# A change to a kernel

A Trainium2 kernel in raw Bass for eight cores. Each change is traced through the code before it is run; then its result is given, and at the end why.

## The inputs

From the reference program:

~~~python
D_MODEL = 1024
BATCH = 16
SEQ = 256
DEPTH = 1
DEC_BATCH = 8
DEC_SEQ = 1024
GRID_W = 64
CHUNK = 64
EPS = 1e-6
N_MOD = 9
D_FF = 2816
GLA_HEADS = 4
GLA_DK = 128
GLA_DV = 256
GLA_LOWRANK = 16
GLA_TAU = 16.0
GLA_QK = GLA_HEADS * GLA_DK
GLA_V = GLA_HEADS * GLA_DV
SSD_HEADS = 16
SSD_HEAD_DIM = 64
SSD_GROUPS = 2
SSD_STATE = 128
SSD_INNER = SSD_HEADS * SSD_HEAD_DIM
SSD_BC = SSD_GROUPS * SSD_STATE
SSD_CONV_DIM = SSD_INNER + 2 * SSD_BC
CONV_K = 3
D_MIX = GLA_V + SSD_INNER
IN_SIZES = (GLA_QK, GLA_QK, GLA_V, GLA_V, GLA_LOWRANK, GLA_LOWRANK,
            SSD_INNER, SSD_CONV_DIM, SSD_HEADS, SSD_HEADS)
N_IN = sum(IN_SIZES)
def setup_inputs(seed: int = 0) -> dict:
    key = jax.random.key(seed)
    ks = jax.random.split(key, 32)
    f32 = jnp.float32
    nrm = lambda k, shape, scale: jax.random.normal(k, shape, f32) * scale
    dt0 = jnp.exp(jax.random.uniform(ks[20], (DEPTH, 2, SSD_HEADS), f32,
                                     math.log(1e-3), math.log(1e-1)))
    return {
        'x_prompt': nrm(ks[0], (BATCH, SEQ, D_MODEL), 1.0),
        'x_sample': nrm(ks[1], (DEC_BATCH, DEC_SEQ, D_MODEL), 1.0),
        'state_gla': nrm(ks[2], (DEC_BATCH, DEPTH, 2, GLA_HEADS, GLA_DK, GLA_DV), 1.0),
        'state_ssd': nrm(ks[3], (DEC_BATCH, DEPTH, 2, SSD_HEADS, SSD_HEAD_DIM, SSD_STATE), 0.1),
        'c': nrm(ks[4], (DEC_BATCH, D_MODEL), 1.0),
        'c_ctx': nrm(ks[5], (D_MODEL,), 1.0),
        'norm_ffn1': 1.0 + nrm(ks[6], (DEPTH, D_MODEL), 0.02),
        'norm_mix': 1.0 + nrm(ks[7], (DEPTH, D_MODEL), 0.02),
        'norm_ffn2': 1.0 + nrm(ks[8], (DEPTH, D_MODEL), 0.02),
        'w_mod': nrm(ks[9], (DEPTH, D_MODEL, N_MOD * D_MODEL), 0.5 * D_MODEL ** -0.5),
        'b_mod': nrm(ks[10], (DEPTH, N_MOD * D_MODEL), 0.02),
        'ffn1_w_in': nrm(ks[11], (DEPTH, D_MODEL, 2 * D_FF), D_MODEL ** -0.5),
        'ffn1_w_out': nrm(ks[12], (DEPTH, D_FF, D_MODEL), D_FF ** -0.5),
        'ffn2_w_in': nrm(ks[13], (DEPTH, D_MODEL, 2 * D_FF), D_MODEL ** -0.5),
        'ffn2_w_out': nrm(ks[14], (DEPTH, D_FF, D_MODEL), D_FF ** -0.5),
        'w_in': nrm(ks[15], (DEPTH, D_MODEL, N_IN), D_MODEL ** -0.5),
        'gla_w_a2': nrm(ks[16], (DEPTH, 2, GLA_LOWRANK, GLA_QK), GLA_LOWRANK ** -0.5),
        'gla_b_a': nrm(ks[17], (DEPTH, 2, GLA_QK), 0.1),
        'gla_norm_w': 1.0 + nrm(ks[18], (DEPTH, GLA_DV), 0.02),
        'conv_w': nrm(ks[19], (DEPTH, CONV_K, CONV_K, SSD_CONV_DIM), 1.0 / CONV_K),
        'conv_b': nrm(ks[21], (DEPTH, SSD_CONV_DIM), 0.02),
        'dt_bias': dt0 + jnp.log(-jnp.expm1(-dt0)),
        'a_log': jnp.log(jax.random.uniform(ks[22], (DEPTH, 2, SSD_HEADS), f32, 1.0, 16.0)),
        'd_skip': 1.0 + nrm(ks[23], (DEPTH, SSD_HEADS), 0.1),
        'ssd_norm_w': 1.0 + nrm(ks[24], (DEPTH, SSD_INNER), 0.02),
        'w_out': nrm(ks[25], (DEPTH, D_MIX, D_MODEL), D_MIX ** -0.5),
        'final_norm': 1.0 + nrm(ks[26], (D_MODEL,), 0.02),
    }
~~~

## The kernel

This version passes the check below. Parts that the changes do not touch are left out, as marked.

~~~python
import contextlib
import numpy as np
import concourse.bass as bass
import concourse.mybir as mybir
from concourse.bass_utils import run_bass_kernel_spmd
F32 = mybir.dt.float32
BF16 = mybir.dt.bfloat16
AF = mybir.ActivationFunctionType
ALU = mybir.AluOpType
D = 1024
TOK = 1536
NCH = 12
# ... lines 13 to 30 left out
    def inc(self, name, *key):
        return self._up(1, name, key)
    def dma(self, name, *key):
        return self._up(16, name, key)
    def at(self, name, *key):
        value = self.table[(name,) + key] if self.table else 1
        return self._sem(name), value
class Banks:
# ... lines 39 to 45 left out
    def take(self, b, kind, *key):
        before = self.last.get(b)
        self.last[b] = (kind,) + key
        self.noted[(kind,) + key] = b
        if before is None:
            return []
        name = self.freed[before[0]]
        sem, value = self.sig.at(name, *before[1:])
        if self.known.get(name, 0) >= value:
            return []
        self.known[name] = value
        return [(sem, value)]
    def ap(self, b):
        return self.ps[:, b * 512:(b + 1) * 512]
    def of(self, kind, *key):
        return self.ap(self.table[(kind,) + key] if self.table else 0)
# ... lines 62 to 64 left out
    def take(self, nelem, dt, align=512):
        self.off = (self.off + align - 1) // align * align
        o = self.base + self.off
        self.off += nelem * _esize(dt)
        assert self.off <= self.size, (self.off, self.size)
        return view(self.sb, o, nelem, dt)
# ... lines 71 to 92 left out
def program(table):
    nc = bass.Bass("TRN2", target_bir_lowering=False)
    def din(name, shape):
        return nc.dram_tensor(name, list(shape), F32, kind="ExternalInput").ap()
    def dout(name, shape):
        return nc.dram_tensor(name, list(shape), F32, kind="ExternalOutput").ap()
# ... lines 99 to 122 left out
    with contextlib.ExitStack() as es:
        sb = es.enter_context(nc.sbuf_tensor("SB", [128, SB_BYTES // 4], F32))
        ps = es.enter_context(nc.psum_tensor("PS", [128, 4096], F32))
        sig = Signals(nc, es, table.get("signals", {}))
        at, inc, dma = sig.at, sig.inc, sig.dma
        banks = Banks(ps, sig, table.get("banks", {}), {
# ... lines 129 to 132 left out
            "rec": "Srec", "str": "Sst", "bb": "eL", "yin": "yadd", "byf": "t1", "byb": "t2",
            "bz": "zs", "yt0": "yT0", "yt1": "yT1", "yo0": "yst0", "yo1": "yst1"})
# ... lines 135 to 150 left out
        for i in range(NSLOT):
            A.off = (A.off + 511) // 512 * 512
            slot_off.append(A.off)
# ... lines 154 to 162 left out
        ARENA = SB_BYTES - arena0
        BC_BYTES = 9 * 512
# ... lines 165 to 181 left out
            def take(self, key, until):
                i = self.turn % NSLOT
                self.turn += 1
                before, self.until[i] = self.until[i], until
                self.noted[key] = i
                return i, ([at(*before)] if before else [])
# ... lines 188 to 193 left out
        MA = Room(sb, arena0, ARENA - BC_BYTES)
# ... lines 195 to 208 left out
        class Mix:
            def __init__(self, w, T0, NT, seqs, v, is2d):
                self.w, self.T0, self.NT, self.seqs, self.v, self.is2d = w, T0, NT, seqs, v, is2d
# ... lines 212 to 214 left out
                self.PADN = 1188 if is2d else 516
                self.taps = [(ky, kx) for ky in range(3) for kx in range(3)] if is2d else [(1, kx) for kx in range(3)]
# ... lines 217 to 219 left out
                MM = Room(sb, o_mm, 20480) if is2d else Room(sb, arena0 + ARENA - BC_BYTES - 20480, 20480)
                MA.size = ARENA - BC_BYTES - (0 if is2d else 20480)
# ... lines 222 to 229 left out
                for b in range(2):
                    MA.off = (MA.off + 511) // 512 * 512
                    o_set.append(MA.off)
                    self.vtok.append(c3(256))
                    self.rs.append(c3(256))
                    self.qi.append([c3(128), c3(128)])
                    self.kit.append([c3(128), c3(128)])
# ... lines 237 to 239 left out
                self.lh = [c4v(MA.take(512, BF16)) for _ in range(3 if is2d else 2)]
                self.ll = [c4v(MA.take(512, BF16)) for _ in range(3 if is2d else 2)]
                if not is2d:
                    self.z_own = MA.take(1024, F32)
                self.Sst_store = [c3(256) for _ in range(2)]
                if is2d:
# ... lines 246 to 249 left out
                else:
                    self.qT, self.kT = [MA.take(512, BF16)], [MA.take(512, BF16)]
                    self.ki = [[c4v(MA.take(512, BF16))] for _ in range(2)]
                    self.Sg = [[MA.take(256, F32) for _ in range(2)] for _ in seqs]
                f3 = lambda n, f: MM.take(n, F32).rearrange("p (c f) -> p c f", f=f)
                self.T_l = [f3(512, 128) for _ in range(2)]
                self.T_Eq = [f3(512, 128) for _ in range(2)]
                self.T_Ek = [f3(512, 128) for _ in range(2)]
                self.comb = [MM.take(NCK * 128, BF16).rearrange("p (c f) -> p c f", f=128) for _ in range(2)]
                self.T_og = [MM.take(512, BF16).rearrange("p (c f) -> p c f", f=256) for _ in range(2)]
                self.T_og.append(cst[:, 384:640].bitcast(BF16).rearrange("p (c f) -> p c f", f=256))
                self.T_gjunk = [MM.take(256, BF16) for _ in range(2)]
                self.ends = [MM.take(4 * NCK, F32, 64).rearrange("p (d c j) -> p d c j", d=2, j=2) for _ in range(2)]
                self.wst = [MM.take(2 * NCK, F32, 64).rearrange("p (d c) -> p d c", d=2) for _ in range(2)]
                self.T_sq = [MM.take(8, F32, 32) for _ in range(4)]
                MA.off = o_set[0]
                self.padv = MA.take(6 * self.PADN, BF16).rearrange("p (j t) -> p j t", j=6)
                assert MA.off <= o_set[1]
                MA.off = o_set[1]
                self.xcBC = MA.take(2 * NT, BF16).rearrange("p (j t) -> p j t", j=2)
                self.x_tok = c3(512)
                self.B_tok = c3(128)
                self.T_junk = MA.take(512, BF16)
                if is2d:
                    self.ssacc = MA.take(2 * NCK, F32, 256)
                assert MA.off <= o_oT
                MA.off = o_oT
                self.yz = [c3(512) for _ in range(2)]
                MA.off = o_front
                self.xcX = MA.take(4 * NT, BF16).rearrange("p (j t) -> p j t", j=4)
                MM.off = 0
                self.Ss = [[MM.take(512, F32) for _ in range(2)] for _ in seqs]
                self.SM = MM.take(2 * 4 * NCK * 8, F32).rearrange("p (d k c h) -> p d k c h", d=2, k=4, c=NCK)
                MM_ph = MM.off
                self.diag = [MM.take(9 * 128, BF16).rearrange("p (t f) -> p t f", t=9) for _ in range(2)]
                MM.off = MM_ph
                self.T_eL = [MM.take(512, F32).rearrange("p (h t) -> p h t", h=4) for _ in range(2)]
                self.T_scr = [MM.take(512, BF16).rearrange("p (h t) -> p h t", h=4) for _ in range(2)]
                self.T_xw = [[MM.take(512, BF16) for _ in range(2)] for _ in seqs]
                if not is2d:
                    self.ssacc = MM.take(2 * NCK, F32, 256)
                MA.off = o_set[0]
                self.Sstore = [c3(512) for _ in range(2)]
# ... lines 293 to 301 stand in the diff
                MA.off = o_set[1]
                self.sst = MA.take(NCK, F32, 256)
                self.rsd = MA.take(NCK, F32, 256)
                self.T_yn = [MA.take(512, BF16) for _ in range(2)]
                if is2d:
                    self.NS = 14
                    self.gate_s = {0: [(0, 0)], 1: [(1, 0)], 2: [(0, 1)], 3: [(1, 1)]}
                    self.qk_s = {0: [("q", 0)], 1: [("k", 0)], 2: [("q", 1)], 3: [("k", 1)]}
                    self.d1_s = {2: [(0, 0)], 3: [(1, 0)], 4: [(0, 1)], 5: [(1, 1)]}
                    self.vr_s = {4: [0], 6: [1], 7: [2], 8: [3], 9: [4], 10: [5], 11: [6], 12: [7]}
                    self.rs_s = {7: [0, 1], 8: [2], 9: [3], 10: [4], 11: [5], 12: [6], 13: [7]}
                    self.kt_s = {8: [0], 9: [1]}
                    self.chain_s = {0: [0, 1], 1: [2, 3], 2: [4, 5], 3: [6, 7]}
                    self.po_s = {4: [0], 5: [1, 2], 6: [3]}
                    self.xc_s = {s: [divmod(s, 2)] for s in range(12)}
                else:
                    self.NS = 8
                    self.gate_s = {0: [(0, 0), (1, 0)]}
                    self.qk_s = {0: [("q", 0)], 1: [("k", 0)]}
                    self.d1_s = {2: [(0, 0), (1, 0)]}
                    self.vr_s = {2: [0], 4: [1], 5: [2], 6: [3]}
                    self.rs_s = {4: [0], 5: [1], 6: [2], 7: [3]}
                    self.kt_s = {5: [0]}
                    self.chain_s = {0: [0], 1: [1]}
                    self.po_s = {2: [0], 3: [1]}
                    self.xc_s = {s: [(s, 0)] for s in range(6)}
                self.units = [(c, d, half) for c in range(NCK) for d in range(2) for half in range(2)]
            def tok(self, tl):
                return slice(self.T0 + tl * 512, self.T0 + (tl + 1) * 512)
            def chunk(self, c):
                return slice(self.T0 + c * 128, self.T0 + (c + 1) * 128)
            def ssd_weights(self, g, j):
                if j < 4:
                    return slots.of(("X", self.w, g), 8, 512)[:, :, j * 128:(j + 1) * 128]
                return slots.of(("BC", self.w, g), 8, 256)[:, :, (j - 4) * 128:(j - 3) * 128]
            def xc(self, j):
                return self.xcX[:, j, :] if j < 4 else self.xcBC[:, j - 4, :]
            def conv_channel(self, g, j):
                return (g * 4 + j) if j < 4 else (8 + g if j == 4 else 10 + g)
            def pad_at(self, j, tl, dy=0, dx=0):
                if self.is2d:
                    pv = self.padv[:, j, :].rearrange("p (r w) -> p r w", r=18)
                    return pv[:, 8 * tl + 1 + dy:8 * tl + 9 + dy, 1 + dx:65 + dx]
                pv = self.padv[:, j, :].rearrange("p (s w) -> p s w", s=2)
                return pv[:, :, 1 + dx:257 + dx]
            def rows(self, a):
                return a.rearrange("p (r w) -> p r w", r=(8 if self.is2d else 2))
# ... lines 349 to 351 left out
            def zs(self, g, c):
                own = self.NCK // 2
                if c >= own:
                    if self.is2d:
                        return hT[:, 2 * (c - own):2 * (c - own) + 2, 0:512].bitcast(F32)
                    z = self.z_own[:, 512 * (c - own):512 * (c - own + 1)]
                elif c > 0:
                    z = self.yz[g][:, 2 * c:2 * c + 2, :].rearrange("p c f -> p (c f)").bitcast(F32)
                else:
                    z = cst[:, 640:1152]
                return z.rearrange("p (j f) -> p j f", j=2)
# ... lines 363 to 372 left out
            def out_slot(self, c):
                return max(4 * c + 3, self.nstep - 1 + 2 * c)
            def carried(self, c):
                return [d for d in (1, 0) if not self.first(d, c)]
            def at_slot(self, ui, after):
                return [c for c in range(self.NCK) if self.out_slot(c) + after == ui]
# ... lines 379 to 383 left out
        f256 = lambda a: a.rearrange("p (c f) -> p c f", f=256)
# ... lines 385 to 394 left out
        def pe_prog(e):
            def begin(kind, *key, bank=None):
                b = banks.next() if bank is None else bank
                for w in banks.take(b, kind, *key):
# ... lines 399 to 419 left out
            def ffn(i):
                for b, jj, t in FF_IN:
# ... lines 422 to 426 left out
                    for kind, c0 in (("g", jj * 128), ("u", 256 + jj * 128)):
                        bk = begin(kind, i, b, jj, t)
                        acc(bk, [(sv[:, k, c0:c0 + 128], hT[:, k, t * 512:(t + 1) * 512]) for k in range(8)]) \
                            .then_inc(*inc("f_" + kind, i, b, jj, t))
# ... lines 431 to 498 left out
            def begin_front(kind, *key):
                return begin(kind, *key, bank=3 + banks.next(5))
            def gla_front(M, h, s):
# ... lines 502 to 509 left out
                for kind, tl in M.qk_s.get(s, ()):
# ... lines 511 to 513 left out
                    c0 = 0 if kind == "q" else 128
                    bk = begin_front(kind, w, h, tl)
                    acc(bk, [(sA[:, k, c0:c0 + 128], hT[:, k, M.tok(tl)]) for k in range(8)]) \
                        .then_inc(*inc("f_" + kind, w, h, tl))
# ... lines 518 to 530 left out
                for c4 in M.kt_s.get(s, ()):
# ... lines 532 to 537 left out
                    for d, kind in ((0, "cF"), (1, "cB")):
                        bk = begin_front(kind, w, h, c4)
# ... lines 540 to 542 left out
                        ins.then_inc(*inc("f_" + kind, w, h, c4))
            def gla_back(M, h, s):
# ... lines 545 to 558 left out
                for c2 in M.po_s.get(s, ()):
                    if c2 == 0:
                        e.wait_ge(*at("Sgst", w, h, nseq - 1, 1, M.nstep - 1))
                    po3 = f256(begin("po", w, h, c2, bank=c2 % 3))
                    for cc in range(2):
                        c = c2 * 2 + cc
                        pairs = [(M.comb[b][:, c, :], M.vtok[b][:, c, :])]
                        for d in range(2):
                            if not M.first(d, c):
                                pairs.append((M.qi[b][d][:, c, :], M.Sst_store[d][:, c, :]))
# ... lines 569 to 593 left out
            def ssd(M, g):
# ... lines 595 to 633 left out
                def st_A(u):
                    c, d, half = u
                    c0 = d * 16 + 8 * g + 4 * half
                    bb = begin("bb", w, g, u, bank=M.units.index(u) % 2)
# ... lines 638 to 645 left out
                def from_states(c):
                    gc = slice(c * 128, (c + 1) * 128)
                    for d in M.carried(c):
                        kind = ("byf", "byb")[d]
                        e.wait_ge(*at("Sst", w, g, d, c))
                        e.matmul(begin(kind, w, g, c, bank=next_misc()), CT[:, gc], M.Sstore[d][:, c, :],
                                 start=True, stop=True).then_inc(*inc("f_" + kind, w, g, c))
# ... lines 653 to 673 left out
                st_A(M.units[0])
                st_A(M.units[1])
                for ui, u in enumerate(M.units):
                    c, d, half = u
                    if ui < M.nstep:
                        states_across(ui)
                        recur(ui)
                    if ui + 2 < len(M.units):
                        st_A(M.units[ui + 2])
                    if ui % 4 == 0:
                        yin = begin("yin", w, g, c, bank=4 + c % 3)
                    e.wait_ge(*at("scr", w, g, u))
                    for h4 in range(4):
                        hh = half * 4 + h4
                        ins = e.matmul(yin[:, hh * 64:(hh + 1) * 64], M.T_scr[ui % 2][:, h4, :],
# ... lines 689 to 698 left out
                    for c_ in M.at_slot(ui, 0):
# ... lines 700 to 767 left out
        def act_prog(e):
# ... lines 769 to 799 left out
            def gla_front(M, h, s):
# ... lines 801 to 810 left out
                for kind, tl in M.qk_s.get(s - 1, ()):
                    e.wait_ge(*at("f_" + kind, w, h, tl))
                    dst, sc = (M.qT, 128.0 ** -0.5) if kind == "q" else (M.kT, 1.0)
                    e.activation(dst[tl], banks.of(kind, w, h, tl), AF.Copy, scale=sc).then_inc(*inc(kind + "T", w, h, tl))
# ... lines 815 to 825 left out
            def gla_back(M, h, s):
# ... lines 827 to 840 left out
                for c2 in M.po_s.get(s - 1, ()):
                    po3, sq = f256(banks.of("po", w, h, c2)), M.T_sq[c2]
# ... lines 843 to 863 left out
                for d in range(2):
                    bk = banks.of("cum", M.w, g, d)
                    e.wait_ge(*at("ncum", M.w, g, d))
                    e.activation(M.SM[:, d, 1], f8(bk[:, 0:n8]), AF.Exp)
                    e.activation(M.SM[:, d, 2], f8(bk[:, n8:2 * n8]), AF.Exp).then_inc(*inc("wend", M.w, g, d))
                    for r in range(2):
                        ins = e.activation(M.SM[64 * r:64 * r + 64, d, 3, :, 0:4],
                                           f8(bk[64 * r:64 * r + 64, 2 * n8:3 * n8])[:, :, r:8:2], AF.Exp)
                    ins.then_inc(*inc("cumS", M.w, g, d))
            def ssd(M, g):
                w, NCK, NTL = M.w, M.NCK, M.NTL
                if g > 0:
                    ssd_cum(M, g)
                    ssd_pad(M, g, [(j, tl) for j in range(6) for tl in range(NTL)])
                for j in range(6):
                    ci = M.conv_channel(g, j)
                    for tl in range(NTL):
                        e.wait_ge(*at("f_cv", w, g, j, tl))
                        e.activation(M.xc(j)[:, tl * 512:(tl + 1) * 512], banks.of("cv", w, g, j, tl), AF.Silu,
                                     bias=colsB[:, 108 + ci:109 + ci]).then_inc(*inc("xc", w, g, j, tl))
                for c in range(NCK):
                    e.wait_ge(*at("f_bz", w, g, c))
                    e.activation(M.zs(g, c), f256(banks.of("bz", w, g, c)), AF.Silu).then_inc(*inc("zs", w, g, c))
                    if c % 2 == 1:
                        e.wait_ge(*at("f_xt1", w, g, c))
                        e.copy(M.x_tok[:, c, :], banks.of("xt1", w, g, c).bitcast(BF16)[:, 0:512]) \
                            .then_inc(*inc("xtok1", w, g, c))
                for c4 in range(NCK // 4):
                    e.wait_ge(*at("f_cb", w, g, c4))
                    e.copy(M.CB[:, c4 * 4:c4 * 4 + 4, :], f128(banks.of("cb", w, g, c4))).then_inc(*inc("CB", w, g, c4))
                def exps(ui, u):
                    c, d, half = u
                    e.wait_ge(*at("f_bb", w, g, u))
                    if ui >= 2:
                        e.wait_ge(*at("scr", w, g, M.units[ui - 2]))
                    for h4 in range(4):
                        hh = half * 4 + h4
                        ins = e.activation(M.T_eL[ui % 2][:, h4, :], banks.of("bb", w, g, u)[:, h4 * 128:(h4 + 1) * 128],
                                           AF.Exp, bias=M.SM[:, d, 0, c, hh:hh + 1])
                    ins.then_inc(*inc("eL", w, g, u))
                def store_states(i):
                    for si, d, c, on in M.steps(i):
# ... lines 906 to 917 stand in the diff
                        o = g * NCK + c
                        e.activation(M.T_junk, M.yz[g][:, c, :], AF.Square, accum_out=M.ssacc[:, o:o + 1]) \
                            .then_inc(*inc("ssq", w, g, c))
            e.wait_ge(*at("cols"))
            e.activation(scT, cols[:, 72:88], AF.Silu).then_inc(*inc("scT"))
            def x_tile(t):
                for c in range(4 * t, 4 * t + 4):
                    e.wait_ge(*at("f_x1", c))
                    e.copy(xT[:, 4:8, c * 128:(c + 1) * 128],
                           banks.of("x1", c).rearrange("p (k t) -> p k t", k=4)).then_inc(*inc("xT1", c))
            x_tile(0)
            norm_squares(0, 0, sq8)
            x_tile(1)
            norm_rstd(0, 0)
            norm_squares(0, 1, sq8)
            x_tile(2)
            norm_rstd(0, 1)
            norm_squares(0, 2, sq8)
            norm_rstd(0, 2)
            e.wait_ge(*at("bcT", 3))
            e.activation(a_bc, a_bc, AF.Exp).then_inc(*inc("aexp"))
            e.wait_ge(*at("derived", 0))
            for t in range(3):
                norm_apply(0, t)
            ffn(0)
            for t in range(3):
                norm_mod(1, t)
            for M in MIX:
                w = M.w
                e.wait_ge(*at("dt_raw", w))
                e.activation(M.dt, M.dt, AF.Exp).then_inc(*inc("dt_e", w))
                e.wait_ge(*at("dt_e", w))
                e.activation(M.dt, M.dt, AF.Ln, bias=1.0).then_inc(*inc("dt", w))
                e.wait_ge(*at("dtmax", w))
                e.activation(M.dta, M.dta, AF.Ln).then_inc(*inc("lndt", w))
                for h in range(5):
                    if h == 4:
                        ssd_cum(M, 0)
                    for s in range(M.NS + 1):
                        if h > 0:
                            gla_back(M, h - 1, s)
                        if h < 4:
                            gla_front(M, h, s)
# ... lines 961 to 998 left out
        def dve_prog(e):
            def mod_add(hb):
                e.wait_ge(*at("f_mod", hb))
                e.tensor_tensor(modT[:, hb * 4:hb * 4 + 4, :],
                                banks.of("mod", hb)[:, 0:8].rearrange("p (j v) -> p j v", v=2),
                                cols[:, hb * 4:hb * 4 + 4].unsqueeze(2).to_broadcast([128, 4, 2]), ALU.add) \
                    .then_inc(*inc("modT", hb))
            def mod_derived(i, hb):
                e.wait_ge(*at("modT", hb))
                nw = cols[:, 88 + 8 * i:96 + 8 * i].unsqueeze(2).to_broadcast([128, 8, 2])
                e.scalar_tensor_tensor(sclT[:, i], modT[:, (3 * i + 1) * 8:(3 * i + 2) * 8, :], 1.0, nw, ALU.add, ALU.mult) \
                    .then_inc(*inc("derived", i))
            def mod_gate(i, hb):
                e.wait_ge(*at("modT", hb))
                e.tensor_scalar(gatT[:, i], modT[:, (3 * i + 2) * 8:(3 * i + 3) * 8, :], 0.5 if i != 1 else 1.0, None,
                                ALU.mult).then_inc(*inc("gate", i))
            def norm_scale(i, t):
                e.wait_ge(*at("rstd", i, t))
                for k in range(8):
# ... lines 1018 to 1020 left out
                    e.tensor_tensor(tmp_of(i, n), xT[:, k, t * 512:(t + 1) * 512], rstd_of(i, t), ALU.mult) \
                        .then_inc(*inc("tm", i, t, k))
            def residual(key, i, m, v, t0, t):
                xs = xT[:, m, t0 + t * 512:t0 + (t + 1) * 512]
                e.wait_ge(*at("f_o", *key))
                e.scalar_tensor_tensor(xs, banks.of("o", *key), gatT[:, i, m, v:v + 1], xs, ALU.mult, ALU.add) \
                    .then_inc(*inc("xres", *key))
            def ffn(i):
                for n, (b, jj, t) in enumerate(FF_IN):
                    e.wait_ge(*at("sgt", i, b, jj, t))
                    e.wait_ge(*at("f_u", i, b, jj, t))
                    e.tensor_tensor(actT[:, 2 * b + jj, t * 512:(t + 1) * 512], tmp[n % 3],
                                    banks.of("u", i, b, jj, t), ALU.mult).then_inc(*inc("actT", i, b, jj, t))
# ... lines 1034 to 1074 left out
            def gla_front(M, h, s):
# ... lines 1076 to 1089 left out
                for d, c4 in M.d1_s.get(s - 1, ()):
# ... lines 1091 to 1097 left out
                    e.tensor_tensor(qi[d][:, cs, :], qT, Eq, ALU.mult).then_inc(*inc("qi0", w, h, d, c4))
                    e.wait_ge(*at("Ek", w, h, d, c4))
                    e.tensor_tensor(ki, kT, Ek, ALU.mult).then_inc(*inc("ki0", w, h, d, c4))
# ... lines 1101 to 1104 left out
                    if c4 == NC4 - 1:
                        NCK = M.NCK
                        e.wait_ge(*at("ki", w, h, d, c4))
                        if d == 0:
                            e.tensor_tensor(wst[:, 0, 1:NCK], ends[:, 0, 1:NCK, 0], ends[:, 0, 0:NCK - 1, 1], ALU.mult) \
                                .then_inc(*inc("wst", w, h, d))
                        else:
                            e.tensor_tensor(wst[:, 1, 0:NCK - 1], ends[:, 1, 0:NCK - 1, 1], ends[:, 1, 1:NCK, 0], ALU.mult) \
                                .then_inc(*inc("wst", w, h, d))
                for c4 in M.kt_s.get(s - 1, ()):
# ... lines 1115 to 1120 left out
                    e.tensor_tensor(comb[:, cs, :], f128(banks.of("cF", w, h, c4)),
                                    tri2b.unsqueeze(1).to_broadcast([128, 4, 128]), ALU.mult).then_inc(*inc("cF", w, h, c4))
# ... lines 1123 to 1126 left out
            def gla_back(M, h, s):
                w, b = M.w, h % 2
                for i in M.chain_s.get(s, ()):
                    for si, d, c, on in M.steps(i):
# ... lines 1131 to 1139 left out
                        else:
                            scale = M.egref(M.ends[b], d, c) if i == 0 else M.wst[b][:, d, c:c + 1]
                            e.wait_ge(*at("Sgst", w, h, si, d, i))
                            e.scalar_tensor_tensor(S, S, scale, kv, ALU.mult, ALU.add).then_inc(*inc("Sg", w, h, si, d, i))
                        if i == M.nstep - 1 and M.seqs[si][2] is not None:
                            e.wait_ge(*at("Sg", w, h, si, d, i))
                            e.tensor_scalar(S, S, M.dlast(M.ends[b], d, c), None, ALU.mult).then_inc(*inc("Sfin", w, h, si, d))
                for c2 in M.po_s.get(s - 2, ()):
                    po3, sq = f256(banks.of("po", w, h, c2)), M.T_sq[c2]
# ... lines 1149 to 1153 left out
                    for cc in range(2):
                        ins = e.scalar_tensor_tensor(M.T_og[c2 % 3][:, cc, :], po3[:, cc, :], sq[:, 4 + cc:5 + cc],
                                                     M.rs[b][:, c2 * 2 + cc, :], ALU.mult, ALU.mult)
                    ins.then_inc(*inc("og", w, h, c2))
            def ssd_border(M, g):
                if M.is2d:
# ... lines 1160 to 1165 left out
            def ssd_diag(M, g, j):
# ... lines 1167 to 1170 left out
                e.tensor_tensor(M.diag[j % 2][:, 0:nt, :], identB.unsqueeze(1).to_broadcast([128, nt, 128]),
                                colsB[:, o:o + (nt - 1) * 12 + 1:12].unsqueeze(2).to_broadcast([128, nt, 128]), ALU.mult) \
                    .then_inc(*inc("diag", M.w, g, j))
            def ssd_cum(M, g):
                n8 = M.NCK * 8
                for d in range(2):
# ... lines 1177 to 1179 left out
                    e.scalar_tensor_tensor(M.SM[:, d, 0], f8(banks.of("cum", M.w, g, d)[:, 0:n8]), -1.0, M.dta[:, :, cl],
                                           ALU.mult, ALU.add).then_inc(*inc("ncum", M.w, g, d))
                    e.wait_ge(*at("wend", M.w, g, d))
                    e.tensor_tensor(M.SM[:, d, 2], M.SM[:, d, 2], M.dt[:, :, cl], ALU.mult).then_inc(*inc("wdt", M.w, g, d))
            def ssd(M, g):
                w, NCK, NTL = M.w, M.NCK, M.NTL
                if g > 0:
                    ssd_cum(M, g)
                    e.wait_ge(*at("ssq", w, g - 1, NCK - 1))
                    ssd_border(M, g)
                    ssd_diag(M, g, 0)
                    ssd_diag(M, g, 1)
                for j in range(2, 6):
                    ssd_diag(M, g, j)
                for c in range(0, NCK, 2):
                    e.wait_ge(*at("f_xt0", w, g, c))
                    e.tensor_copy(M.x_tok[:, c, :], banks.of("xt0", w, g, c).bitcast(BF16)[:, 0:512]) \
                        .then_inc(*inc("xtok0", w, g, c))
                for c4 in range(NCK // 4):
                    e.wait_ge(*at("f_bt", w, g, c4))
                    e.tensor_copy(M.B_tok[:, c4 * 4:c4 * 4 + 4, :],
                                  f128(banks.of("bt", w, g, c4).bitcast(BF16)[:, 0:512])).then_inc(*inc("btok", w, g, c4))
                e.tensor_tensor(M.dskD[:, 0], identB.unsqueeze(1).to_broadcast([128, 4, 128]),
                                dskH[:, 4 * g:4 * g + 4].unsqueeze(2).to_broadcast([128, 4, 128]), ALU.mult)
                e.tensor_tensor(M.dskD[:, 1], identB.unsqueeze(1).to_broadcast([128, 4, 128]),
                                dskL[:, 4 * g:4 * g + 4].unsqueeze(2).to_broadcast([128, 4, 128]), ALU.mult) \
                    .then_inc(*inc("dskD", w, g))
                for si, (cs, init, oidx) in enumerate(M.seqs):
                    for d in range(2):
                        if init == "zero":
                            if g > 0:
                                e.wait_ge(*at("nss", w, g - 1, len(M.seqs) - 1, 1, 3))
                            e.memset(M.Ss[si][d], 0.0).then_inc(*inc("Szero", w, g, si, d))
                def recur(i):
                    for si, d, c, on in M.steps(i):
                        if on:
                            if M.first(d, c):
                                e.wait_ge(*at("Szero", w, g, si, d))
                            else:
                                e.wait_ge(*at("f_str", w, g, d, c))
                            e.wait_ge(*at("f_rec", w, g, si, d, i))
                            for q in range(4):
                                S = M.Ss[si][d][:, q * 128:(q + 1) * 128]
                                ins = e.scalar_tensor_tensor(S, S, M.SM[:, d, 3, c, q:q + 1],
                                                             banks.of("rec", w, g, si, d, i)[:, q * 128:(q + 1) * 128],
                                                             ALU.mult, ALU.add)
# ... lines 1226 to 1234 stand in the diff
                    e.wait_ge(*at(("t1", "t2")[d], w, g, c))
# ... lines 1236 to 1243 stand in the diff
                    e.wait_ge(*at("zs", w, g, c))
                    e.tensor_tensor(f256(M.yz[g][:, c, :]), f256(t), M.zs(g, c), ALU.mult).then_inc(*inc("yz", w, g, c))
                e.wait_ge(*at("wdt", w, g, 1))
                e.wait_ge(*at("xtok0", w, g, NCK - 2))
                e.wait_ge(*at("cumS", w, g, 1))
                e.wait_ge(*at("xtok1", w, g, NCK - 1))
                for ui in range(len(M.units) + 4):
                    if ui < len(M.units):
                        u = M.units[ui]
                        c, d, half = u
                        if ui % 16 == 0:
                            e.wait_ge(*at("CB", w, g, c // 4))
                        e.wait_ge(*at("eL", w, g, u))
                        if ui >= 2:
                            e.wait_ge(*at("f_scr", w, g, M.units[ui - 2]))
                        e.tensor_tensor(M.T_scr[ui % 2], M.T_eL[ui % 2], M.CB[:, c, :].unsqueeze(1).to_broadcast([128, 4, 128]),
                                        ALU.mult).then_inc(*inc("scr", w, g, u))
                    if ui < M.nstep:
# ... lines 1262 to 1269 stand in the diff
                e.tensor_tensor(M.sst, M.ssacc[:, 0:NCK], M.ssacc[:, NCK:2 * NCK], ALU.add).then_inc(*inc("sst", w))
                e.wait_ge(*at("rsd", w))
                for c in range(NCK):
                    for g in range(2):
                        if c > 0:
                            e.wait_ge(*at("f_yt%d" % g, w, c - 1))
                        e.scalar_tensor_tensor(M.T_yn[g], M.yz[g][:, c, :], M.rsd[:, c:c + 1],
                                               snw_bc[:, g * 512:(g + 1) * 512], ALU.mult, ALU.mult).then_inc(*inc("yn", w, c, g))
                        if g == 0:
                            e.wait_ge(*at("f_yt0", w, c))
                            e.tensor_copy(M.yT[:, 0:4, c * 128:(c + 1) * 128],
                                          banks.of("yt0", w, c).bitcast(BF16)[:, 0:512].rearrange("p (j t) -> p j t", j=4)) \
                                .then_inc(*inc("yT0", w, c))
                if w == 1:
                    norm_scale(2, 0)
                outproj_ssd(M)
            e.wait_ge(*at("consts", 2))
            e.tensor_copy(cstb, cst)
            e.wait_ge(*at("f_rt"))
            bk = banks.of("rt")
            e.tensor_copy(cols[:, 0:120], bk[:, 0:120])
            e.tensor_copy(cols[:, 120:240], bk[:, 128:248]).then_inc(*inc("cols"))
            e.wait_ge(*at("cols"))
            def x_tile(t):
                for c in range(4 * t, 4 * t + 4):
                    e.wait_ge(*at("f_x0", c))
                    e.tensor_copy(xT[:, 0:4, c * 128:(c + 1) * 128],
                                  banks.of("x0", c).rearrange("p (k t) -> p k t", k=4)).then_inc(*inc("xT0", c))
            for n, (lo, hi) in enumerate(((0, 256), (256, 768), (768, 1280), (1280, 1360))):
                e.wait_ge(*at("f_row", n))
                dst = gnw_bc if n == 0 else bcT[:, lo - 256:hi - 256]
                e.tensor_copy(dst, banks.of("row", n)[:, 0:hi - lo]).then_inc(*inc("bcT", n))
            e.wait_ge(*at("bcT", 3))
            for r in range(2):
                ins = e.tensor_copy(dskF[64 * r:64 * r + 64, :], dsk_bc[64 * r:64 * r + 64, r:16:2])
            ins.then_inc(*inc("dsk", 0))
            e.wait_ge(*at("dsk", 0))
            e.tensor_copy(dskH, dskF).then_inc(*inc("dsk", 1))
            e.wait_ge(*at("dsk", 1))
            e.tensor_tensor(dskL, dskF, dskH, ALU.subtract).then_inc(*inc("dsk", 2))
            x_tile(0)
            x_tile(1)
# ... lines 1312 to 1314 left out
            e.tensor_scalar(a_bc, a_bc, -1.0, None, ALU.mult).then_inc(*inc("a_bc"))
# ... lines 1316 to 1323 left out
            for M in MIX:
# ... lines 1325 to 1336 left out
                e.tensor_tensor(M.dt, banks.of("dtp", w)[:, 0:NCK * 32].rearrange("p (c h) -> p c h", h=32), c32(dtb_bc),
                                ALU.add).then_inc(*inc("dt_raw", w))
                e.wait_ge(*at("dt", w))
                e.tensor_tensor(M.dta, M.dt, c32(a_bc), ALU.mult).then_inc(*inc("dta", w))
# ... lines 1341 to 1348 left out
                        ssd_cum(M, 0)
                        ssd_border(M, 0)
                    for s in range(M.NS + 1):
                        if h > 0:
                            gla_back(M, h - 1, s)
                        if h < 4:
                            gla_front(M, h, s)
                e.wait_ge(*at("f_ot", w, 3, NCK // 2 - 1))
                ssd_diag(M, 0, 0)
                ssd_diag(M, 0, 1)
                outproj_gla(M)
                for g in range(2):
                    ssd(M, g)
                ssd_out(M)
            norm_scale(2, 2)
            ffn(2)
            final_stage(2)
        def pool_prog(e):
            def load(key, k, pieces, until):
                i, waits = slots.take(key, until)
                for w in waits:
                    e.wait_ge(*w)
                ncol = sum(p.shape[1] for p in pieces)
                sv = view(sb, slot_off[i], k * ncol, BF16).rearrange("p (k c) -> p k c", k=k)
                o = 0
                for p in pieces:
                    n = p.shape[1]
                    e.dma_start(out=sv[:, :, o:o + n], in_=p.rearrange("(k p) c -> p k c", p=128)) \
                        .then_inc(*dma("slot%d" % i, key))
                    o += n
            def mod(hb):
                load(("mod", hb), 8, [w_mod[:, hb * 512:(hb + 1) * 512]], ("f_mod", hb))
            def ffn(i):
                wi, wo = f_in[i], f_out[i]
                for b in range(11):
                    load(("in", i, b), 8, [wi[:, b * 256:(b + 1) * 256], wi[:, DFF + b * 256:DFF + (b + 1) * 256]],
                         ("f_u", i, b, 1, 2))
                    if mod_after_in(i, b):
                        mod(mod_after_in(i, b))
                for m in range(8):
                    load(("out", i, m), 22, [wo[:, m * 128:(m + 1) * 128]], ("f_o", i, m, 2))
                    if mod_after_out(i, m):
# ... lines 1391 to 1396 stand in the diff
                            if i > 0:
                                e.wait_ge(*at("f_rec", w, g, si, d, i - 1))
                            e.tensor_tensor(v3(M.T_xw[si][d]), v3(M.x_tok[:, c, :]), bc3(M.SM[:, d, 2, c, :]), ALU.mult) \
                                .then_inc(*inc("xw", w, g, si, d, i))
                e.wait_ge(*at("wdt", w, g, 1))
                e.wait_ge(*at("xtok0", w, g, NCK - 2))
                e.wait_ge(*at("xtok1", w, g, NCK - 1))
# ... lines 1404 to 1409 stand in the diff
                    load(("wo", M.w, part, blk), nk, [w_out[row0:row0 + nk * 128, blk * ncol:(blk + 1) * ncol]],
                         ("f_o", 1, M.w, part, (blk + 1) * (ncol // 128) - 1, M.NTL - 1))
            def gate_weight(M, h):
                for c4 in range(M.NCK // 4):
                    e.wait_ge(*at("rs", M.w, h, c4 * 4 + 3))
                    r4 = M.rs[h % 2][:, c4 * 4:c4 * 4 + 4, :]
                    ins = e.tensor_tensor(r4, r4, gnw_bc.unsqueeze(1).to_broadcast([128, 4, 256]), ALU.mult)
                ins.then_inc(*inc("rsw", M.w, h))
            for hb in range(4):
                mod(hb)
            e.wait_ge(*at("bcT", 3))
            e.wait_ge(*at("bcT", 0))
            for d in range(2):
                e.dma_start(out=wa2[32 * d:32 * d + 16, :], in_=w_a2[d]).then_inc(*dma("wa2", 2 * d))
                e.dma_start(out=wa2[32 * d + 16:32 * d + 17, :], in_=b_a[d:d + 1, :]).then_inc(*dma("wa2", 2 * d + 1))
            ffn(0)
            for M in MIX:
                w, NCK, NTL = M.w, M.NCK, M.NTL
                load(("lr", w), 8, [w_in[:, 3072:3104], w_in[:, 5664:5696]], ("f_dtp", w))
                def ssd_loads(g):
                    load(("X", w, g), 8, [w_in[:, 4128 + g * 512:4128 + (g + 1) * 512]], ("f_xc", w, g, 3, NTL - 1))
                    load(("BC", w, g), 8, [w_in[:, 5152 + g * 128:5152 + (g + 1) * 128],
                                           w_in[:, 5408 + g * 128:5408 + (g + 1) * 128]], ("f_xc", w, g, 5, NTL - 1))
                def gla_loads(h):
                    load(("A", w, h), 8, [w_in[:, h * 128:(h + 1) * 128], w_in[:, 512 + h * 128:512 + (h + 1) * 128]],
                         ("f_k", w, h, NTL - 1))
                    load(("B", w, h), 8, [w_in[:, 1024 + h * 256:1024 + (h + 1) * 256],
                                          w_in[:, 2048 + h * 256:2048 + (h + 1) * 256]], ("f_vr", w, h, NCK - 1))
                gla_loads(0)
                gla_loads(1)
                for h in range(4):
                    gate_weight(M, h)
                    if h < 2:
                        gla_loads(h + 2)
                    elif h == 2:
                        ssd_loads(0)
                    else:
                        wout(M, 0, 0, 8)
                for g in range(2):
                    if g == 1:
                        ssd_loads(1)
                    load(("Z", w, g), 8, [w_in[:, 3104 + g * 512:3104 + (g + 1) * 512]], ("f_bz", w, g, NCK - 1))
# ... lines 1452 to 1455 left out
        def sp_prog(e):
# ... lines 1457 to 1463 left out
            for M in MIX:
                w = M.w
                for h in range(4):
                    for si, (cs, init, oidx) in enumerate(M.seqs):
                        for d in range(2):
                            if init == "load":
                                e.wait_ge(*(at("Sgst", w, h - 1, si, 1, M.nstep - 1) if h else at("yz", 0, 1, 0)))
# ... lines 1471 to 1511 left out
def make_in_maps(inputs):
# ... lines 1513 to 1530 left out
    for i in range(8):
# ... lines 1532 to 1547 left out
        maps.append(m)
# ... lines 1549 to 1569 left out
~~~

## The check

Each version is built for the chip and then run in the instruction-level simulator with its race detector on. The run must end, and the outputs must be finite and agree with the reference within bounds. A version can fail by a data race, a semaphore race, a deadlock, NaN or inf, wrong values, a read of memory that it has not written, or a refusal by the build. The simulator fills memory that was never written with NaN and refuses most reads of bytes that still belong to an earlier tile. The race detector takes semaphore waits and drains, with what follows from them, as order. Queue order serves between TensorE's matmuls and transposes, except in the row-tile case below; on another engine it does not order a compute instruction's write after an earlier compute instruction's read, whatever the distance. It also counts as data races, when nothing orders them, two engines on one PSUM bank and 32-partition quadrant, reads included; two matmuls from different row tiles of one tiling mode into one bank and quadrant; and two Pool instructions in which different Q7 cores both read or both write the same 16 partitions, the cores being counted from each operand's start partition. A wait on an engine's compute instruction covers its earlier compute instructions. Most reads of SBUF or PSUM bytes last written under another tensor's name are refused, padding included.

## Change 1, to the kernel above

~~~diff
--- before.py
+++ after.py
@@ -293,9 +293,10 @@
                 assert MA.off <= o_set[1]
                 MA.off = o_front + 8 * 1024
                 self.CB = c3(128, F32)
-                self.T_t1 = MA.take(512, F32)
                 spare = MM if is2d else MA
+                self.T_t1 = [MA.take(512, F32)]
                 self.T_t2 = spare.take(512, F32)
+                self.T_t1.append(MM.take(512, F32) if is2d else self.T_t2)
                 self.dskD = spare.take(2 * 4 * 128, BF16).rearrange("p (n j f) -> p n j f", n=2, j=4)
                 MA.off = o_set[0]
                 self.yT = MA.take(8 * NT, BF16).rearrange("p (j t) -> p j t", j=8)
@@ -906,12 +907,12 @@
                         if i > 0 or M.seqs[si][1] == "load":
                             e.wait_ge(*at("f_str", w, g, d, c))
                             e.copy(M.Sstore[d][:, c, :], banks.of("str", w, g, d, c)).then_inc(*inc("Sst", w, g, d, c))
-                for ui in range(len(M.units) + 4):
+                for ui in range(len(M.units) + 5):
                     if ui < len(M.units):
                         exps(ui, M.units[ui])
                     if ui < M.nstep:
                         store_states(ui)
-                    for c in M.at_slot(ui, 4):
+                    for c in M.at_slot(ui, 5):
                         e.wait_ge(*at("yz", w, g, c))
                         if c > 0:
                             e.wait_ge(*at("ssq", w, g, c - 1))
@@ -1226,9 +1227,15 @@
                             ins.then_inc(*inc("Srec", w, g, si, d, i))
                 def combine(c):
                     for d in M.carried(c):
-                        out, kind = ((M.T_t1, "byf"), (M.T_t2, "byb"))[d]
-                        if c > 0:
-                            e.wait_ge(*at("yz", w, g, c - 1))
+                        kind = ("byf", "byb")[d]
+                        if len(M.carried(c)) > 1 and d == 1:
+                            out = M.T_t2
+                            if c > 0:
+                                e.wait_ge(*at("tsum", w, g, c - 1))
+                        else:
+                            out = M.T_t1[c % 2]
+                            if c > 1:
+                                e.wait_ge(*at("yz", w, g, c - 2))
                         e.wait_ge(*at("f_" + kind, w, g, c))
                         e.tensor_tensor(v3(out), v3(banks.of(kind, w, g, c)), bc3(M.SM[:, d, 1, c, :]), ALU.mult) \
                             .then_inc(*inc(("t1", "t2")[d], w, g, c))
@@ -1236,8 +1243,10 @@
                     e.wait_ge(*at("f_scr", w, g, (c, 1, 1)))
                     e.tensor_tensor(out, out, banks.of("yin", w, g, c), ALU.add).then_inc(*inc("yadd", w, g, c))
                 def gated(c):
-                    t = (M.T_t1, M.T_t2)[M.carried(c)[-1]]
+                    t = M.T_t1[c % 2]
                     e.wait_ge(*at("yadd", w, g, c))
+                    if c == NCK - 1:
+                        e.wait_ge(*at("yz", w, g, c - 1))
                     if len(M.carried(c)) > 1:
                         e.tensor_tensor(t, t, M.T_t2, ALU.add).then_inc(*inc("tsum", w, g, c))
                         e.wait_ge(*at("tsum", w, g, c))
@@ -1262,8 +1271,8 @@
                         recur(ui)
                     for c in M.at_slot(ui, 1):
                         combine(c)
-                    for c in M.at_slot(ui, 2):
-                        gated(c)
+                    if ui == M.out_slot(NCK - 1) + 2:
+                        gated(NCK - 1)
             def ssd_out(M):
                 w, NCK = M.w, M.NCK
                 e.wait_ge(*at("ssq", w, 1, NCK - 1))
@@ -1391,6 +1400,15 @@
                         mod(mod_after_out(i, m))
             def ssd(M, g):
                 w, NCK = M.w, M.NCK
+                def gated(c):
+                    t = M.T_t1[c % 2]
+                    e.wait_ge(*at("yadd", w, g, c))
+                    if c == 0:
+                        e.wait_ge(*at("zs", w, g, NCK - 1))
+                    if len(M.carried(c)) > 1:
+                        e.tensor_tensor(t, t, M.T_t2, ALU.add).then_inc(*inc("tsum", w, g, c))
+                        e.wait_ge(*at("tsum", w, g, c))
+                    e.tensor_tensor(f256(M.yz[g][:, c, :]), f256(t), M.zs(g, c), ALU.mult).then_inc(*inc("yz", w, g, c))
                 def weighted_x(i):
                     for si, d, c, on in M.steps(i):
                         if on:
@@ -1404,6 +1422,8 @@
                 e.wait_ge(*at("btok", w, g, NCK // 4 - 1))
                 for i in range(M.nstep):
                     weighted_x(i)
+                for c in range(NCK - 1):
+                    gated(c)
             def wout(M, part, row0, nk):
                 ncol = 512 if nk > 2 else 1024
                 for blk in range(1024 // ncol):
~~~

### Trace

1. The diff, hunk by hunk.
 - Buffers: `T_t1` becomes a list. Entry 1 is a new `MM.take(512, F32)` when `is2d`, otherwise the same bytes as `T_t2`.
 - ACT: the square of chunk c moves from `at_slot(ui, 4)` to `at_slot(ui, 5)`, and the loop is one trip longer.
 - DVE `combine`: picks `T_t1[c % 2]` or `T_t2`, and waits on `tsum` of c-1 or `yz` of c-2 in place of `yz` of c-1.
 - DVE `gated`: uses `T_t1[c % 2]` and adds a `yz` wait for the last chunk.
 - DVE loop: only `gated(NCK - 1)` is left there.
 - Pool: a new `gated` for c = 0..NCK-2, after all `weighted_x` trips. It increments `tsum` and `yz`.

2. Shapes. TOK = 1536 splits into a 512-token part with NCK = 4 and a 1024-token part with NCK = 8. The SP line `at("yz", 0, 1, 0)`, used before the h = 0 state load, points to w = 0 as the short part, run first. The short part has two sequences of two chunks, and `"zero"` appears as an init, so each chunk most plausibly carries one direction there (the lines of `first` are left out). The long part loads its states and most plausibly carries both.

3. Do the buffers of `combine` and `gated` agree? With both directions, `carried` gives d = 1 and then d = 0. The final `out` is `T_t1[c % 2]`, the `t1` wait matches it, and `yadd` lands there. `gated` adds `T_t2` to the same buffer. With one direction, `out` is `T_t1[c % 2]` for either d, and `T_t2` is only an alias of entry 1. This closes.

4. Reuse of `T_t1`. `combine(2)` rewrites entry 0 after `at("yz", w, g, 0)`, and `combine(3)` rewrites entry 1 after `yz` of 1. `T_t2` is rewritten after `tsum` of c-1, which reads it. At c = 0 of g = 1, DVE has already waited on `ssq` of the last chunk of g = 0 and so on its `yz`. The memory order closes, provided those `yz` values mean what their keys say.

5. Space and legality. In the long part MM grows by 2048 bytes. MM's limit there is 20480 bytes, and with one sequence its takes up to `dskD` come to just that. The Pool operands `t`, `M.T_t2`, `M.zs` and `yz[g]` are SBUF. The PSUM reads stay on DVE in `combine`, which fits the Trainium skill's PSUM page, by which GpSimd cannot touch PSUM.

6. ACT timing. `out_slot(c)` for NCK = 4 and nstep = 2 is max(4c+3, 1+2c) = 3, 7, 11, 15. The units number 16, the last square falls at ui = 20, and `range(16 + 5)` ends at 20. For NCK = 8 the last slot is 31, and 31 + 5 = 36 is the last of 37 trips. DVE runs `range(len(M.units) + 4)` and needs 15 + 2 = 17, or 33. Both close.

7. Which instructions now increment `yz`? Pool does `inc("yz", w, g, c)` for c = 0..NCK-2, and DVE does it for NCK-1. The helpers read `inc(self, name, *key)`, returning `self._up(1, name, key)`, and `at` returns `self._sem(name), value`. The semaphore goes by name alone, and no engine is passed. The value is one number per key from a table. The body of `_up` is left out. The printed interface gives it only an amount, a name and a key, which suits a running count per name in the order in which the engine programs are traced. The printed code names apart what two engines share: `xtok0` on DVE and `xtok1` on ACT, `xT0` and `xT1`.

8. Values if DVE is traced before Pool, as the functions stand. DVE takes (0,0,3) = 1, (0,1,3) = 2, (1,0,7) = 3 and (1,1,7) = 4. Pool follows with (0,0,0) = 5, (0,0,1) = 6 and (0,0,2) = 7. At run time in w = 0, g = 0, Pool's chunks 0 and 1 need `yadd` of 0 and 1, which DVE gives without any `yz` wait, so the semaphore reaches 2. `combine(2)` then waits for `yz` ≥ 5. Pool's chunk 2 waits on `yadd` of 2, behind that wait. DVE's only nearby increment, in `gated(3)`, lies later in its queue. Nothing raises the semaphore past 2, and ACT's wait for chunk 0 at 5 also never passes.

9. Values if Pool is traced first. Pool takes (0,0,0..2) = 1..3, (0,1,0..2) = 4..6, (1,0,0..6) = 7..13 and (1,1,0..6) = 14..20. DVE's (0,0,3) is then 21. In g = 0 the waits for 1, 2 and 3 pass and DVE raises the semaphore to 4. ACT waits for 21 before the square of chunk 3, and DVE at g = 1 waits on `ssq` of that chunk. This order hangs too, only later. `tsum` has the same fault in the long part.

10. Could an order by run time save it? Such an order would exist: DVE's `yz` wait before `gated(NCK - 1)` and Pool's `yadd` waits in the next group put the increments in sequence. That would serve only if the table were numbered that way, and nothing printed does so. That DVE wait also has a memory reason, given next.

11. Does Pool overwrite a `zs` still being read? For c = 1 and NCK = 4, own is 2, and `zs(g, 1)` is `yz[g][:, 2:4]` seen as F32. Pool's `gated(1)` reads it, and `gated(2)` writes `yz[g][:, 2]`. `gated(2)` waits on `yadd` of 2; `combine(2)` waits on `yz` of 0, not of 1. With one carried direction there is no `tsum` wait either. Pool queue order does not count as order for a write after a read, so this write is an unordered pair. In the long part the Pool wait on `tsum` of c covers the earlier `gated(c-1)`. DVE's last chunk is covered by its `yz` wait. This is a second fault, a data race, reached only when `gated(2)` runs.

12. Other Pool neighbours. `gated(0)` waits on `zs` of NCK-1, so ACT's writes into `yz[g]` and the other `zs` homes precede it. The add on `t` is followed by its own `tsum` wait before the product reads `t`. These close.

13. Ranking. With the count in DVE-then-Pool order, `combine(2)` of the first group stops before Pool's `gated(2)` can run, so the hang comes before the data race. With Pool counted first, or with correct numbering, the race of step 11 would come first. A semaphore race is less likely, since the increments that run before the stop come from Pool alone. The forecast is a deadlock: `yz` gets increments from two engines under one counted name. The main alternative is a data race on `yz[g]`.

Verdict before the run: it deadlocks (chance of passing: 8 in 100).

### Result

The version deadlocked.

~~~text
DeadlockException: Deadlock detected!
simulate(): machine quiescent with 5 timeline(s) still parked — deadlock:
  Core 0: ACT waits for PL, PL waits for DVE, DVE waits for ACT.
  Core 0: ACT is stuck at I-11292 (EventSemaphore, just before kernel.py:920): s_yz (Sem221) is 2 and must be >= 5. PL I-16238 (TensorTensor, kernel.py:1411) would add 1, but comes 1 instruction after I-16237, where PL is stuck; 21 more instructions would add to it.
  Core 0: PL is stuck at I-16237 (EventSemaphore, just before kernel.py:1411): s_yadd (Sem190) is 2 and must be >= 3. DVE I-14128 (TensorTensor, kernel.py:1244) would add 1, but comes 17 instructions after I-14111, where DVE is stuck; 21 more instructions would add to it.
  Core 0: DVE is stuck at I-14111 (EventSemaphore, just before kernel.py:1268): s_eL (Sem182) is 9 and must be >= 10. ACT I-11299 (Activation, kernel.py:902) would add 1, but comes 7 instructions after I-11292, where ACT is stuck; 86 more instructions would add to it.
  Core 0: PE is stuck at I-3788 (EventSemaphore, just before kernel.py:639): s_eL (Sem182) is 9 and must be >= 10. ACT I-11299 (Activation, kernel.py:902) would add 1, but comes 7 instructions after I-11292, where ACT is stuck; 86 more instructions would add to it.
  Core 0: SP is stuck at I-16572 (EventSemaphore, just before kernel.py:1511): s_Srec (Sem181) is 8 and must be >= 13. DVE I-14198 (TensorScalarPtr, kernel.py:1224) would add 1, but comes 87 instructions after I-14111, where DVE is stuck; 35 more instructions would add to it.
~~~

## Trying a fix

Steps 7 and 8 found it: DVE's increments number first, so chunk 0 is s_yz 5 while Pool has given 2. ACT parks there first, at its chunk 0 square, holding DVE at s_eL 10. DVE's last chunk needs another count, tsum too; step 11's race needs a wait.

~~~diff
--- before.py
+++ after.py
@@ -914,5 +914,5 @@
                         store_states(ui)
                     for c in M.at_slot(ui, 5):
-                        e.wait_ge(*at("yz", w, g, c))
+                        e.wait_ge(*(at("yz", w, g, c) if c < NCK - 1 else at("yadd", w, g, NCK + 1)))
                         if c > 0:
                             e.wait_ge(*at("ssq", w, g, c - 1))
@@ -1249,8 +1249,8 @@
                         e.wait_ge(*at("yz", w, g, c - 1))
                     if len(M.carried(c)) > 1:
-                        e.tensor_tensor(t, t, M.T_t2, ALU.add).then_inc(*inc("tsum", w, g, c))
-                        e.wait_ge(*at("tsum", w, g, c))
+                        e.tensor_tensor(t, t, M.T_t2, ALU.add).then_inc(*inc("yadd", w, g, NCK))
+                        e.wait_ge(*at("yadd", w, g, NCK))
                     e.wait_ge(*at("zs", w, g, c))
-                    e.tensor_tensor(f256(M.yz[g][:, c, :]), f256(t), M.zs(g, c), ALU.mult).then_inc(*inc("yz", w, g, c))
+                    e.tensor_tensor(f256(M.yz[g][:, c, :]), f256(t), M.zs(g, c), ALU.mult).then_inc(*inc("yadd", w, g, NCK + 1))
                 e.wait_ge(*at("wdt", w, g, 1))
                 e.wait_ge(*at("xtok0", w, g, NCK - 2))
@@ -1406,4 +1406,6 @@
                     if c == 0:
                         e.wait_ge(*at("zs", w, g, NCK - 1))
+                    else:
+                        e.wait_ge(*at("yz", w, g, c - 1))
                     if len(M.carried(c)) > 1:
                         e.tensor_tensor(t, t, M.T_t2, ALU.add).then_inc(*inc("tsum", w, g, c))
~~~

yz and tsum now count Pool alone. DVE's last sum and product use new keys of yadd, which DVE alone raises in its own order, so no semaphore is added. Pool's wait on the previous chunk's yz orders the zs read before the overwrite in the short part. The main risk is a left-out wait on yz of NCK - 1, whose key no longer exists; a further fault behind the hang is less likely. Chance of passing: 82 in 100.

The patched version passed the check.

The run confirms that with one engine per count the ring is gone; it was not run on a chip. The patch cures the fault and keeps DVE's last chunk on DVE. Pool's wait on the previous chunk's `yz` adds more order than step 11 asks for: by that step it is needed only at `gated(2)` of the short part. No run tested that hunk alone. The forecast's risk of a left-out wait on `yz` of NCK - 1 was a guess; none stopped this run.

## Why change 1 failed

`inc` and `at` take a semaphore by name and a value by key, so a name used by two engines is one count. Its values follow the order in which the engine programs are traced, as the message's value for chunk 0 shows, while the increments arrive in run-time order. Before the change DVE alone raised `yz` and `tsum`, so the two orders were the same.

A chip would hang too (not run): the Trainium skill's page on debugging hangs lists unsatisfiable semaphore waits as a cause.

The trace in hindsight. The forecast was right. Steps 7 and 8 decided it: one count per name, DVE numbered first, and a stop at 2.

Step 8 is false in "`combine(2)` then waits for `yz` ≥ 5" and step 13 in "`combine(2)` of the first group stops": DVE stops at `s_eL` >= 10 in trip 9, and `combine(2)` is due in trip 12. ACT's wait on `yz`, named last in step 8, is met first, at trip `out_slot(0) + 5` = 8.

Step 7 rested on the unseen `_up`, steps 2 and 11 on the unseen `first`; the value 5 settles the numbering and makes step 9 moot. Step 11's race (not run) stands: the patched version orders it with Pool's `e.wait_ge(*at("yz", w, g, c - 1))`.

To carry over. When a change moves some increments of a counted semaphore to another engine, number every increment in tracing order and compare it with the order at run time. If they differ, a wait can ask for a count that cannot be reached in time, or pass before the increment that it is meant for.
